# A change to a kernel

A Trainium2 kernel in raw Bass. Each change is traced through the code before it is run; then its result is given, and at the end why.

## The inputs

From the reference program:

~~~python
D_MODEL = 2048
BATCH = 1
SEQ = 256
DEPTH = 2
GRID_W = 64
CTX_LEN = 256
N_MIXERS = 2
N_HEADS = 16
N_KV_HEADS = 4
HEAD_DIM = D_MODEL // N_HEADS
KV_GROUP = N_HEADS // N_KV_HEADS
KV_DIM = N_KV_HEADS * HEAD_DIM
QKV_DIM = D_MODEL + 2 * KV_DIM
ROPE_THETA = 10000.0
Q_BLOCK = 128
N_FOURIER_GROUPS = 8
FOURIER_GROUP_DIM = D_MODEL // N_FOURIER_GROUPS
D_FF = 4 * D_MODEL
N_MOD = 6
EPS = 1e-6
N_ATTN_LAYERS = (DEPTH + N_MIXERS - 1) // N_MIXERS
N_FOURIER_LAYERS = DEPTH // N_MIXERS
kernel_name = "hybrid_gqa_fourier_dit_block"
_drawn_inputs = setup_inputs
def setup_inputs(seed: int = 0) -> dict:
    key = jax.random.key(seed)
    ks = jax.random.split(key, 16)
    f32 = jnp.float32
    def normal(k, shape, std):
        return jax.random.normal(k, shape, f32) * std
    return {
        "x": normal(ks[0], (BATCH, SEQ, D_MODEL), 1.0),
        "c": normal(ks[1], (BATCH, D_MODEL), 1.0),
        "ctx": normal(ks[2], (BATCH, CTX_LEN, D_MODEL), 1.0),
        "c_ctx": normal(ks[3], (D_MODEL,), 1.0),
        "ada_w": normal(ks[4], (DEPTH, D_MODEL, N_MOD * D_MODEL), 0.02),
        "ada_b": normal(ks[5], (DEPTH, N_MOD * D_MODEL), 0.05),
        "norm_mix_g": 1.0 + normal(ks[6], (DEPTH, D_MODEL), 0.02),
        "norm_mlp_g": 1.0 + normal(ks[7], (DEPTH, D_MODEL), 0.02),
        "attn_w_qkv": normal(ks[8], (N_ATTN_LAYERS, D_MODEL, QKV_DIM), D_MODEL ** -0.5),
        "attn_q_norm_g": 1.0 + normal(ks[9], (N_ATTN_LAYERS, HEAD_DIM), 0.02),
        "attn_k_norm_g": 1.0 + normal(ks[10], (N_ATTN_LAYERS, HEAD_DIM), 0.02),
        "attn_w_o": normal(ks[11], (N_ATTN_LAYERS, D_MODEL, D_MODEL), D_MODEL ** -0.5),
        "fourier_w_o": normal(ks[12], (N_FOURIER_LAYERS, D_MODEL, D_MODEL), D_MODEL ** -0.5),
        "mlp_w1": normal(ks[13], (DEPTH, D_MODEL, D_FF), D_MODEL ** -0.5),
        "mlp_w2": normal(ks[14], (DEPTH, D_FF, D_MODEL), D_FF ** -0.5),
        "final_norm_g": 1.0 + normal(ks[15], (D_MODEL,), 0.02),
    }
def setup_inputs(seed=0):
    import zlib
    import numpy as np
    out = dict(_drawn_inputs(seed))
    spreads = {}
    factors = {'norm_mix_g': 8.0,
     'norm_mlp_g': 2.786,
     'attn_q_norm_g': 8.0,
     'attn_k_norm_g': 8.0,
     'final_norm_g': 2.774}
    for name, (base, spread) in spreads.items():
        noise = np.random.default_rng([zlib.crc32(name.encode()), seed]).standard_normal(out[name].shape)
        drawn = base * np.exp(spread * noise) if base else spread * noise
        out[name] = __import__('jax').numpy.asarray(drawn.astype(out[name].dtype))
    for name, factor in factors.items():
        out[name] = (out[name] * factor).astype(out[name].dtype)
    return out
~~~

## The kernel

This version passes the check below. Parts that the changes do not touch are left out, as marked.

~~~python
from contextlib import ExitStack
import numpy as np
import concourse.bass as bass
from concourse import mybir
F32 = mybir.dt.float32
F32R = mybir.dt.float32r
ALU = mybir.AluOpType
ACT = mybir.ActivationFunctionType
AX_X = mybir.AxisListType.X
P = 128
D = 2048
KT = D // P
T = 256
# ... lines 14 to 22 left out
RAW = 3
# ... lines 24 to 75 left out
def folded(v):
    return 32 + sum(len(EARLY_TENSOR[w]) + 1 for w in range(v))
def vector_halves(j):
    return 2 * sum(p <= j for p in EARLY_VECTOR[0] + EARLY_VECTOR[1])
def start_count(n):
    return sum(start_slot(m) == start_slot(n) for m in range(n + 1))
def vector_count(i):
    return sum(start_slot(m) == vector_slot(i) for m in range(32)) + sum(vector_slot(m) == vector_slot(i) for m in range(i + 1))
def summed_before(i):
    return i if i < 16 else i - 32
BLOCKED = (0, 2)
HEADS_AT = (1, 3, 7, 9, 11, 13)
ROTATE_AT = (0, 2, 5, 7, 9, 11)
SQUARES_AT = (0, 1, 2, 3, 4, 5)
WOVEN_SPLITS = (4, 8, 11, 12, 16, 21, 22, 25, 29, 33, 36)
WO_BANKS = (0, 1, 4, 5, 6, 7, 0, 1)
def ops_at(q):
    return tuple((j, 1) for j in range(8)) if q in BLOCKED else ((0, 2), (2, 2), (4, 2), (6, 1), (7, 1))
def ops_before(q):
    return sum(len(ops_at(p)) for p in range(q))
def full_before(q):
    return sum(4 if p in BLOCKED else 7 for p in range(q))
def row_count(v, b):
    return 4 * ROWS[v] + b + 1
def row_full(v):
    return row_count(v, 3)
V_C, V_CC, V_MIX, V_MLP = 0, 16, 32, 64
N_MISC = 96
def layer_block(nc, x, c, ctx_in, c_ctx, ada_w, ada_b, norm_mix_g, norm_mlp_g, w_qkv, q_g, k_g, w_o,
                fourier_w, w1, w2, final_g, ident_in, rope_in, dft_in, out):
    stack = ExitStack()
    base = [(nc.sbuf_base + 31) // 32 * 32]
    def place(name, shape, dt, at):
        return nc.alloc_sbuf_tensor_at(name, shape, dt, offset=at)
    def sb(name, shape, dt=F32):
        at = base[0]
        base[0] += (int(np.prod(shape[1:])) * 4 + 31) // 32 * 32
        return place(name, shape, dt, at)
    x_tm = sb("x_tm", [P, 2, D])
    hh_at = base[0]
    hh = sb("hh", [P, KT, 2, T], F32R)
    xT = place("xT", [P, KT, 2, T], F32, hh_at)[:, :, 1, :]
    h_hi, h_lo = hh[:, :, 0, :], hh[:, :, 1, :]
    shared = base[0]
# ... lines 120 to 131 left out
    mod_col = sb("mod_col", [P, 192])
# ... lines 133 to 135 left out
    ada_rows = sb("ada_rows", [P, 2 * T])
# ... lines 137 to 142 left out
    a_col = sb("a_col", [P, 6, KT])
# ... lines 144 to 153 left out
    hc = place("hc", [P, KT, 2, T], F32R, shared)
    ctxT = place("ctxT", [P, KT, 2, T], F32, shared)[:, :, 1, :]
# ... lines 156 to 170 left out
    kT = place("kT", [P, KV_HEADS, 2 * T], F32, shared)
    qT = place("qT", [P, HEADS, T], F32, shared + 8192)
    probT = place("probT", [P, 2, 4, T], F32, shared + 24576)
    prob = place("prob", [P, 3, 2 * T], F32, shared + 32768)
# ... lines 175 to 178 left out
    u = place("u", [P, FT, T], F32, shared)
    z_hi = place("z_hi", [P, 2, 2, 2, P + 2], F32R, shared)
    z_lo = place("z_lo", [P, 2, 2, 2, P + 2], F32R, shared + 8192)
    dft = place("dft", [P, 2, 3 * T], F32, shared + 16384)
    dft_hi = place("dft_hi", [P, 2, 3 * T], F32R, shared + 22528)
    dft_lo = place("dft_lo", [P, 2, 3 * T], F32R, shared + 28672)
# ... lines 185 to 192 left out
    hT = place("hT", [P, 4, 2, T], F32, shared + 36864)
    xn = place("xn", [P, 2, D], F32, shared + 49152)
    gate_rows = [place("gate_rows0", [P, 512], F32, hh_at + 10 * 2048), place("gate_rows1", [P, 512], F32, shared + 61440)]
    ps = stack.enter_context(nc.psum_tensor("ps", [P, 8, 512], F32))
    def sem(name):
        return stack.enter_context(nc.semaphore(name))
# ... lines 199 to 257 left out
    a_ready = sem("a_ready")
    eps_set = sem("eps_set")
    mod_done = sem("mod_done")
    hhi_ready = sem("hhi_ready")
    h_ready = sem("h_ready")
    dve_step = sem("dve_step")
    score_ready = sem("score_ready")
    max_ready = sem("max_ready")
    exp_ready = sem("exp_ready")
    prob_ready = sem("prob_ready")
    probT_ready = sem("probT_ready")
    probT_out = sem("probT_out")
    pv_ready = sem("pv_ready")
    o_hi_ready = sem("o_hi_ready")
    o_ready = sem("o_ready")
    bank_full = sem("bank_full")
    gated_ready = sem("gated_ready")
    x_blk = sem("x_blk")
    sq_done = sem("sq_done")
    ss_ready = sem("ss_ready")
    root_ready = sem("root_ready")
    xn_ready = sem("xn_ready")
# ... lines 280 to 286 stand in the diff
    u_ready = sem("u_ready")
    uhi_ready = sem("uhi_ready")
    ulo_ready = sem("ulo_ready")
    fin_in = sem("fin_in")
    dft_hi_ready = sem("dft_hi_ready")
    dft_ready = sem("dft_ready")
    z_mm = sem("z_mm")
    zhi_ready = sem("zhi_ready")
    z_ready = sem("z_ready")
    y_mm = sem("y_mm")
    yhi_ready = sem("yhi_ready")
    y_ready = sem("y_ready")
    weighted = sem("weighted")
    inverted = sem("inverted")
    fin_act = sem("fin_act")
    fin_dve = sem("fin_dve")
    out_done = sem("out_done")
    wqkv_v = w_qkv[0].rearrange("(g k p) (b n) -> g b p k n", p=P, k=4, n=512)
    wo_v = w_o[0].rearrange("(q k p) (b n) -> b q p k n", p=P, k=4, n=512)
# ... lines 306 to 320 left out
    def bank_at(q, j):
        if q in BLOCKED:
# ... lines 323 to 326 left out
    def _(sp):
# ... lines 328 to 331 left out
        def load_columns(piece, src):
            if piece >= RAW:
                sp.wait_ge(lo_ready, 2 * (piece - RAW) + 2)
            dst = raw[:, piece % RAW, :, :].rearrange("p h (k n) -> p (h k) n", k=2)
            sp.dma_start(dst, src).then_inc(raw_in[piece % RAW], 16)
# ... lines 337 to 368 left out
        for l in range(2):
# ... lines 370 to 373 left out
            for b in range(16):
# ... lines 375 to 378 left out
                if b == 5:
                    sp.wait_ge(xT_ready, 16 * l + 8)
# ... lines 381 to 396 left out
    def _(pool):
        def load_start(n):
# ... lines 399 to 404 left out
            dst = ring(start_slot(n)).rearrange("p (k c) -> p k c", k=4)
            pool.dma_start(dst, start_v[n // 8, n % 8 // 4, n % 4]).then_inc(ada_in[start_slot(n)], 16)
# ... lines 407 to 459 left out
    def _(act):
# ... lines 461 to 500 left out
        def root_in(st):
            act.wait_ge(xss_ready, st + 1)
            act.activation(rst_in[:, st, 1:2], rst_in[:, st, 0:1], ACT.Sqrt,
                           bias=eps_col[:, 1:2]).then_inc(xroot_ready, 1)
# ... lines 505 to 516 left out
        def shape_first():
            act.wait_ge(a_ready, 1)
            for half in range(2):
                kts = slice(2 * half, 2 * half + 2)
                for kt in range(2 * half, 2 * half + 2):
                    act.activation(xT[:, kt, :], xT[:, kt, :], ACT.Identity, bias=mod_col[:, kt:kt + 1],
                                   scale=a_col[:, 0, kt:kt + 1]).then_inc(mod_done, 1)
                act.wait_ge(mod_done, 2 * half + 2)
                act.activation(h_hi[:, kts, :], xT[:, kts, :], ACT.Copy).then_inc((hhi_first, hhi_ready)[half], 1)
        def shape(g, n):
            src, dst, shift = ((xT, h_hi, mod_col), (ctxT, hc_hi, modc_col))[n]
            act.wait_ge(a_ready, 2 * g + n + 1)
            if g == 0 and n == 1:
                act.wait_ge(ctx_T_out, 8)
            for kt in range(4 * g, 4 * g + 4):
                act.activation(src[:, kt, :], src[:, kt, :], ACT.Identity, bias=shift[:, kt:kt + 1],
                               scale=a_col[:, n, kt:kt + 1]).then_inc(mod_done, 1)
            act.wait_ge(mod_done, 4 * (2 * g + n + 1))
            act.activation(dst[:, 4 * g:4 * g + 4, :], src[:, 4 * g:4 * g + 4, :], ACT.Copy).then_inc(hhi_ready, 1)
# ... lines 536 to 546 left out
        def k_squares():
# ... lines 548 to 551 left out
            act.activation(k_rs[:, :, :], k_ss[:, :, :], ACT.Sqrt, bias=eps_col[:, 0:1]).then_inc(k_root, 1)
# ... lines 553 to 556 left out
        def q_roots(b, n):
            act.wait_ge(head_sq_done, 16 + 8 * (b + n))
            act.activation(q_rs[:, 4 * b:4 * (b + n), :], q_ss[:, 4 * b:4 * (b + n), :], ACT.Sqrt,
                           bias=eps_col[:, 0:1]).then_inc(q_root, 1)
        def heads_out(i, bank):
            act.wait_ge(head_T, i + 1)
            src = ps[:, bank, :].rearrange("p (h t) -> p h t", h=4)
            if i < 4:
                dst = kT[:, :, i * P:(i + 1) * P]
            else:
                b, tt = (i - 4) // 2, i % 2
                dst = qT[:, 4 * b:4 * b + 4, tt * P:(tt + 1) * P]
            act.activation(dst, src, ACT.Copy).then_inc(head_T_out, 1)
# ... lines 570 to 634 left out
        for n in range(38):
            if 2 <= n < 7:
                turned_out(n - 2)
            if n < 32:
# ... lines 639 to 642 left out
                act.activation(prob[:, n % 3, :], ps[:, 4 + n % 2, :], ACT.Exp, bias=nmax[:, n, 1:2],
                               scale=q_rs[:, h, tt:tt + 1], accum_out=nmax[:, n, 2:3]).then_inc(exp_ready, 1)
            if n >= 5 and n % 2 == 1 and n < 37:
# ... lines 646 to 653 left out
                act.activation(h_hi[:, h, :], ps[:, 7, 0:T], ACT.Copy).then_inc(o_hi_ready, 1)
# ... lines 655 to 668 left out
        def square_banks(q, j, n):
            tt, nb, bank = bank_at(q, j)
            op, base = ops_at(q).index((j, n)), ops_before(q)
            act.wait_ge(x_blk, 8 * q + j + n)
            if q in BLOCKED:
# ... lines 674 to 676 left out
            else:
                act.wait_ge(sq_done, base + min(op, 3))
                part, at = op - 2 * tt, 512 * (j % 2) if n == 1 else 0
            if q and part == 0:
                act.wait_ge(root_ready, 2 * (q - 1) + tt + 1)
            act.activation(junk[:, at:at + 512 * n], x_tm[:, tt, 512 * nb:512 * (nb + n)], ACT.Square, scale=D ** -0.5,
                           accum_out=ss[:, 5 * tt + 1 + part:5 * tt + 2 + part]).then_inc(sq_done, 1)
        def root_of(q, tt):
            count, n = ((7, 4), (8, 4))[tt] if q in BLOCKED else ((2, 2), (5, 3))[tt]
            act.wait_ge(sq_done, ops_before(q) + count)
            act.wait_ge(ss_ready, 2 * q + tt + 1)
            act.activation(rstd[:, tt, 1:2], ss[:, 5 * tt + n:5 * tt + n + 1], ACT.Sqrt,
                           bias=rstd[:, tt, 0:1]).then_inc(root_ready, 1)
        def modulate(q, i, bank, shift, gained):
            act.wait_ge(xT_ready, 8 * q + i + 1)
            if i == 0:
                act.wait_ge(a_ready, gained)
            if 8 * q + i >= 4:
# ... lines 695 to 701 stand in the diff
            for b in blocks:
                cols = slice(512 * b, 512 * (b + 1))
                act.activation(y_rows[:, tt, cols], y_rows[:, tt, cols], ACT.Copy, scale=rstd[:, tt, 1:2]).then_inc(fin_act, 1)
        def stage_end(q, next_first):
            if q not in BLOCKED:
                square_banks(q, 0, 2)
                square_banks(q, 2, 2)
                root_of(q, 0)
                if q == 1:
                    act.wait_ge(rows_T, LAID[7] - 5)
                    act.activation(ada_rows[:, :], ps[:, 7, :], ACT.Copy).then_inc(rows_copied, 1)
                if q == 3:
                    scaled(0, range(4))
                square_banks(q, 4, 2)
                square_banks(q, 6, 1)
            else:
                square_banks(q, 6, 1)
                root_of(q, 0)
# ... lines 720 to 733 left out
        for l in range(2):
            if l == 1:
                shift = mod_col[:, 96:112]
                for i in range(2):
                    modulate(1, i, 6 + i % 2, shift, 10)
                row_out(6, range(2, 4), 2)
                for g in range(9):
# ... lines 741 to 746 left out
                    if g + 2 < 8:
                        modulate(1, g + 2, 6 + g % 2, shift, 10)
                    if g >= 1:
                        act.wait_ge(y_mm, g)
                        act.activation(h_hi[:, 2 * g - 2:2 * g, :], ps[:, 4 + (g - 1) % 2, :].rearrange("p (a t) -> p a t", a=2),
                                       ACT.Copy, scale=1.0 / T).then_inc(yhi_ready, 1)
# ... lines 753 to 768 left out
            shift = mod_col[:, 96 * l + 48:96 * l + 64]
            split_hi(first + 2)
            modulate(q, 0, 4, shift, 9 + 2 * l)
            modulate(q, 1, 5, shift, 9 + 2 * l)
            split_hi(first + 3)
            modulate(q, 2, 6, shift, 9 + 2 * l)
            def b_half(blk):
# ... lines 776 to 780 left out
                act.activation(rows, ps[:, bank0:bank0 + 4, T:2 * T], ACT.Copy).then_inc(b_out, 1)
# ... lines 782 to 787 left out
            for s in range(128):
                blk, p = s // 8, s % 8
                if blk == 0 and p < 5:
                    modulate(q, p + 3, 4 + (p + 3) % 4, shift, 9 + 2 * l)
# ... lines 792 to 802 left out
            def u_hi(i):
# ... lines 804 to 808 left out
                act.activation(h_hi[:, slot:slot + 2, :], u[:, 2 * i:2 * i + 2, :], ACT.Copy).then_inc(uhi_ready, 1)
# ... lines 810 to 838 left out
    def _(dve):
        def split_lo(s):
            dve.wait_ge(hi_ready, s + 1)
            hi, lo = w_slot(s)
            nc.vector.tensor_tensor(lo, raw[:, s // 2 % RAW, s % 2, :], hi.bitcast(F32), ALU.subtract).then_inc(lo_ready, 1)
        def ada_step(v, t):
# ... lines 845 to 865 left out
            if t == 0:
                ins = nc.vector.tensor_scalar(sum_of(v)[:, :], ring(slot), col, None, ALU.mult)
            else:
                ins = nc.vector.scalar_tensor_tensor(sum_of(v)[:, :], ring(slot), col, sum_of(v)[:, :],
                                                     ALU.mult, ALU.add)
            ins.then_inc(ada_used, 1)
        def add_bias(v, row):
            dve.wait_ge(ada_used, summed_before(KT * v) + KT)
            dve.wait_ge(bias_in, 16 * (ROWS[v] + 1))
            nc.vector.tensor_tensor(sum_of(v)[0:1, :], sum_of(v)[0:1, :], row[0:1, :], ALU.add).then_inc(biased, 1)
        def gate_add(v, bank):
# ... lines 877 to 879 left out
            nc.vector.tensor_tensor(rows[:, :], ps[:, bank, :], rows[:, :], ALU.add).then_inc(gate_row, 1)
        def take_col(v, bank):
# ... lines 882 to 884 left out
            if v in LAID:
                nc.vector.tensor_tensor(mod_col[:, col:col + 16].rearrange("p (j f) -> p j f", j=4),
                                        ps[:, bank, 0:16].rearrange("p (f j) -> p j f", j=4),
                                        bias_col[:, col:col + 16].rearrange("p (j f) -> p j f", j=4), ALU.add).then_inc(mod_ready, 1)
            else:
                nc.vector.tensor_tensor(mod_col[:, col:col + 16], ps[:, bank, 0:16], bias_col[:, col:col + 16],
                                        ALU.add).then_inc(mod_ready, 1)
        def gain_tm(q, g0, col, v):
# ... lines 893 to 896 left out
            nc.vector.scalar_tensor_tensor(a_col[:, q + 2, :], mod_col[:, col:col + 16], 1.0, misc[:, g0:g0 + KT], ALU.add,
                                           ALU.mult).then_inc(a_ready, 1)
# ... lines 899 to 913 left out
        nc.vector.tensor_tensor(pick[:, :].rearrange("p (h v) -> p h v", h=2), corners[:, 0, :, 0:2], corners[:, 1, :, 0:2],
                                ALU.add).then_inc(pick_ready, 1)
# ... lines 916 to 919 left out
        nc.vector.tensor_tensor(silu[:, :, 0:2], misc[:, 0:32].rearrange("p (a t) -> p t a", a=2),
                                sig[:, :].rearrange("p (a t) -> p t a", a=2), ALU.mult).then_inc(silu_ready, 1)
        def total_in(st):
            dve.wait_ge(xs_done, 4 * st + 4)
            nc.vector.tensor_reduce(rst_in[:, st, 0:1], ss_in[:, 4 * st:4 * st + 4], AX_X, ALU.add).then_inc(xss_ready, 1)
        def normed_in(st):
            src, dst = (x_tm, xn_in) if st < 2 else (c_rows, c_rows)
            dve.wait_ge(xroot_ready, st + 1)
            step(nc.vector.reciprocal(rst_in[:, st, 1:2], rst_in[:, st, 1:2]))
            for b in range(2):
                cols = slice(1024 * b, 1024 * (b + 1))
                nc.vector.tensor_scalar(dst[:, st % 2, cols], src[:, st % 2, cols], rst_in[:, st, 1:2], ROOT_D,
                                        ALU.mult, ALU.mult).then_inc(xn_made, 1)
        def take_mods(g):
# ... lines 934 to 937 left out
            for v, dst in enumerate((mod_col, modc_col)):
                for m in range(2):
                    at = slice(16 * m + 4 * g, 16 * m + 4 * g + 4)
                    nc.vector.tensor_tensor(dst[:, at].rearrange("p (h f) -> p h f", h=2), cols[:, v, m],
                                            bias_col[:, at].rearrange("p (h f) -> p h f", h=2), ALU.add).then_inc(start_mods, 1)
            dve.wait_ge(start_mods, 4 * g + 4)
            for v, dst in enumerate((mod_col, modc_col)):
                nc.vector.scalar_tensor_tensor(a_col[:, v, 4 * g:4 * g + 4], dst[:, 16 + 4 * g:20 + 4 * g], 1.0,
                                               misc[:, V_MIX + 4 * g:V_MIX + 4 * g + 4], ALU.add, ALU.mult).then_inc(a_ready, 1)
        def lower_first(half):
            kts = slice(2 * half, 2 * half + 2)
            dve.wait_ge((hhi_first, hhi_ready)[half], 1)
            nc.vector.tensor_tensor(h_lo[:, kts, :], xT[:, kts, :], h_hi[:, kts, :].bitcast(F32),
                                    ALU.subtract).then_inc((h_first, h_ready)[half], 1)
        def lower(g, n):
            src, hi, lo = ((xT, h_hi, h_lo), (ctxT, hc_hi, hc_lo))[n]
            kts = slice(4 * g, 4 * g + 4)
            dve.wait_ge(hhi_ready, 2 * g + n + 1)
            nc.vector.tensor_tensor(lo[:, kts, :], src[:, kts, :], hi[:, kts, :].bitcast(F32),
                                    ALU.subtract).then_inc(h_ready, 1)
        def add_product(r):
            p, cb, tt = product_at(r)
            dve.wait_ge(prod_done, r + 1)
            nc.vector.tensor_tensor(accumulator(cb, tt), ps[:, product_bank(r), :], accumulator(cb, tt), ALU.add).then_inc(acc_add, 1)
        def tables():
            dve.wait_ge(rope_in_sem, 48)
            for qk in range(2):
                g = gains[:, qk:qk + 1, :]
                nc.vector.tensor_tensor(tab[:, qk, 0], rope[:, 0], g.to_broadcast([P, 2, HD]), ALU.mult).then_inc(tab_ready, 1)
                pair = g.rearrange("p a (i e) -> p a i e", e=2)
                sin = rope[:, 1].rearrange("p t (i e) -> p t i e", e=2)
                dst = tab[:, qk, 1].rearrange("p t (i e) -> p t i e", e=2)
                for e in range(2):
                    nc.vector.tensor_tensor(dst[:, :, :, e], sin[:, :, :, e], pair[:, :, :, 1 - e].to_broadcast([P, 2, HD // 2]),
                                            ALU.mult).then_inc(tab_ready, 1)
            dve.wait_ge(tab_ready, 6)
        def rotate(flat, qk, tt, slot):
# ... lines 975 to 978 left out
            for e in range(2):
                nc.vector.tensor_tensor(out[:, :, :, e], pairs[:, :, :, 1 - e], sin[:, :, :, e].to_broadcast([P, 4, HD // 2]),
                                        ALU.mult).then_inc(turn_done, 1)
            rotated[0] += 2
            dve.wait_ge(turn_done, rotated[0])
            step(nc.vector.tensor_tensor(src, src, tab[:, qk, 0, tt:tt + 1, :].to_broadcast([P, 4, HD]), ALU.mult))
            return nc.vector.tensor_tensor(flat, flat, turned[:, slot, :], ALU.add)
        rotated = [0]
        def k_epilogue(tt):
            if tt == 0:
                dve.wait_ge(k_root, 1)
                step(nc.vector.reciprocal(k_rs[:, :, :], k_rs[:, :, :]))
                step(nc.vector.tensor_scalar(k_rs[:, :, :], k_rs[:, :, :], ROOT_HD, None, ALU.mult))
# ... lines 992 to 995 left out
            else:
                step(nc.vector.tensor_tensor(k4, k4, gains[:, 1:2, :].to_broadcast([P, 4, HD]), ALU.mult))
            nc.vector.tensor_tensor(k4, k4, k_rs[:, tt, :].unsqueeze(2).to_broadcast([P, 4, HD]), ALU.mult).then_inc(epi_done, 1)
# ... lines 999 to 1011 left out
        for i, (dst, w) in enumerate(((bias_col[:, 0:96], 96), (bias_col[:, 96:192], 96), (misc[:, 32:96], 64))):
            dve.wait_ge(vec_T, 3)
            nc.vector.tensor_copy(dst, ps[:, 7, i * P:i * P + w]).then_inc(vec_ready, 1)
# ... lines 1015 to 1066 left out
        def early_sum(j, half):
            slot, v = vector_slot(16 + j), j // KT
            cols = slice(1024 * half, 1024 * (half + 1))
            dst, col = (spare[7], ada_sum)[v][:, cols], silu[:, j % KT, 0:1]
# ... lines 1071 to 1076 left out
            if first:
                ins = nc.vector.tensor_scalar(dst, ring(slot)[:, cols], col, None, ALU.mult)
            else:
                dve.wait_ge(early_used, vector_halves(j) - 2)
                ins = nc.vector.scalar_tensor_tensor(dst, ring(slot)[:, cols], col, dst, ALU.mult, ALU.add)
            ins.then_inc(early_used, 1)
        def take_early(v):
            dve.wait_ge(col_mm, 4 + v)
            cols = slice(48 + 16 * (v - 1), 64 + 16 * (v - 1))
            nc.vector.tensor_tensor(mod_col[:, cols].rearrange("p (j f) -> p j f", j=4),
                                    ps[:, 2, 0:16].rearrange("p (f j) -> p j f", j=4),
                                    bias_col[:, cols].rearrange("p (j f) -> p j f", j=4), ALU.add).then_inc(early_ready, 1)
        for n in range(38):
            if n < 32:
# ... lines 1091 to 1093 left out
                nc.vector.scalar_tensor_tensor(nmax[:, n, 1:2], nmax[:, n, 0:1], -1.0, q_rs[:, h, tt:tt + 1], ALU.mult,
                                               ALU.mult).then_inc(max_ready, 1)
            m = n - 1
            if 0 <= m < 32:
                dve.wait_ge(exp_ready, m + 1)
                step(nc.vector.reciprocal(nmax[:, m, 3:4], nmax[:, m, 2:3]))
                nc.vector.tensor_scalar(prob[:, m % 3, :], prob[:, m % 3, :], nmax[:, m, 3:4], None, ALU.mult).then_inc(prob_ready, 1)
# ... lines 1101 to 1108 left out
            if n >= 5 and n % 2 == 1 and n < 37:
                h = (n - 5) // 2
                dve.wait_ge(o_hi_ready, h + 1)
                nc.vector.tensor_tensor(h_lo[:, h, :], ps[:, 7, 0:T], h_hi[:, h, :].bitcast(F32), ALU.subtract).then_inc(o_ready, 1)
# ... lines 1113 to 1124 left out
        def gate_banks(q, j, n):
            tt, nb, bank = bank_at(q, j)
            cols = slice(512 * nb, 512 * (nb + n))
            last, op = j + n - 1, ops_at(q).index((j, n))
            if q in BLOCKED and tt == 0:
                dve.wait_ge(bank_full, full_before(q) + j // 2 + 1)
            elif q in BLOCKED:
# ... lines 1132 to 1141 left out
            buf = gated[:, op % 2, 0:512 * n]
            nc.vector.tensor_tensor(buf.rearrange("p (a t) -> p a t", a=n), ps[:, bank:bank + n, :],
                                    (ada_sum if q == 2 else g_row)[:, cols].rearrange("p (a t) -> p a t", a=n), ALU.mult).then_inc(gated_ready, 1)
            dve.wait_ge(gated_ready, ops_before(q) + op + 1)
            nc.vector.tensor_tensor(x_tm[:, tt, cols], x_tm[:, tt, cols], buf, ALU.add).then_inc(x_blk, n)
        def total(q, tt):
            count, n = ((6, 4), (6, 4))[tt] if q in BLOCKED else ((1, 2), (4, 3))[tt]
            dve.wait_ge(sq_done, ops_before(q) + count)
            nc.vector.tensor_reduce(rstd[:, tt, 0:1], ss[:, 5 * tt:5 * tt + n], AX_X, ALU.add).then_inc(ss_ready, 1)
        def invert(q, tt):
            dve.wait_ge(root_ready, 2 * q + tt + 1)
            ins = nc.vector.reciprocal(rstd[:, tt, 1:2], rstd[:, tt, 1:2])
            if q == 3:
                ins.then_inc(inverted, 1)
                dve.wait_ge(inverted, tt + 1)
            else:
                step(ins)
        def normed(q, tt, b):
            cols = slice(512 * b, 512 * (b + 1))
            nc.vector.tensor_scalar(xn[:, tt, cols], x_tm[:, tt, cols], rstd[:, tt, 1:2], None, ALU.mult).then_inc(xn_ready, 1)
        def h_split(q, i):
            c0 = 8 * q + i
            dve.wait_ge(hT_ready, 2 * c0 + 2)
            nc.vector.tensor_copy(h_hi[:, 2 * i:2 * i + 2, :], hT[:, i % 4]).then_inc(h16_ready, 1)
# ... lines 1166 to 1184 stand in the diff
            gate_banks(q, 0, 2)
            if q == 3:
                weigh(0, 0, 2)
            gate_banks(q, 2, 2)
            if q == 3:
                weigh(0, 2, 2)
            total(q, 0)
            invert(q, 0)
            if q == 1:
                for b in range(4):
                    normed(q, 0, b)
            gate_banks(q, 4, 2)
            if q == 3:
                weigh(1, 0, 2)
            else:
                take_col(7, 7)
            gate_banks(q, 6, 1)
            if q == 3:
# ... lines 1203 to 1208 left out
            if q == 1:
                for b in range(4):
                    normed(q, 1, b)
            else:
                dve.wait_ge(weighted, 5)
                for b in range(2):
                    cols = slice(512 * b, 512 * (b + 1))
                    nc.vector.tensor_scalar(y_rows[:, 1, cols], y_rows[:, 1, cols], rstd[:, 1, 1:2], None,
                                            ALU.mult).then_inc(fin_dve, 1)
        def weigh(tt, b, n):
# ... lines 1219 to 1222 left out
            nc.vector.tensor_tensor(y_rows[:, tt, cols], x_tm[:, tt, cols], late_row[:, cols], ALU.mult).then_inc(weighted, 1)
        for l in range(2):
            if l == 1:
                h_split(1, 0)
                h_split(1, 1)
                for g in range(9):
                    if g < 8:
                        for nt in range(2):
                            dve.wait_ge(zhi_ready, 2 * g + nt + 1)
                            nc.vector.tensor_tensor(z_lo[:, g % 2, nt], z_bank(g, nt), z_hi[:, g % 2, nt].bitcast(F32),
                                                    ALU.subtract).then_inc(z_ready, 1)
                    if g + 2 < 8:
                        h_split(1, g + 2)
                    if g >= 1:
                        dve.wait_ge(yhi_ready, g)
                        nc.vector.scalar_tensor_tensor(h_lo[:, 2 * g - 2:2 * g, :],
                                                       ps[:, 4 + (g - 1) % 2, :].rearrange("p (a t) -> p a t", a=2), 1.0 / T,
                                                       h_hi[:, 2 * g - 2:2 * g, :].bitcast(F32),
                                                       ALU.mult, ALU.subtract).then_inc(y_ready, 1)
# ... lines 1242 to 1253 left out
                    if i in (1, 2, 9, 10, 17, 18):
                        gate_banks(0, i // 8 * 2 + (i - 1) % 2, 1)
            else:
                ada_step(v, 3)
                ada_step(v, 4)
                for s in range(28):
                    if s in FOURIER_STEPS:
                        ada_step(v, 5 + FOURIER_STEPS.index(s))
                    split_lo(first + s + LOOKAHEAD)
                    if s % 8 in (1, 2) and s >= 8:
                        gate_banks(2, (s // 8 - 1) * 2 + (s - 1) % 2, 1)
            q = 2 * l
            def scales():
                if l == 0:
                    take_early(2)
                    gain_tm(0, V_MLP, 64, 2)
                else:
                    take_col(v, 2)
# ... lines 1272 to 1278 stand in the diff
            h_split(q, 2)
            split_lo(first + 3)
            def add_halves(blk):
                bank0 = 4 * (blk % 2)
                rows = u[:, 4 * blk:4 * blk + 4, :]
                dve.wait_ge(b_out, 16 * l + blk + 1)
                nc.vector.tensor_tensor(rows, ps[:, bank0:bank0 + 4, 0:T], rows, ALU.add).then_inc(ab_ready, 1)
            sums = step_slices(l)
            for s in range(128):
                blk, p = s // 8, s % 8
                if blk == 0 and p < 5:
                    h_split(q, p + 3)
                if blk and p == 0:
                    add_halves(blk - 1)
                if s < 124:
                    split_lo(first + s + LOOKAHEAD)
                if s in sums:
                    ada_step(*sums[s])
# ... lines 1297 to 1303 left out
            def u_lo(i):
                slot = 2 * (i % 8)
                dve.wait_ge(uhi_ready, 32 * l + i + 1)
                nc.vector.tensor_tensor(h_lo[:, slot:slot + 2, :], u[:, 2 * i:2 * i + 2, :],
                                        h_hi[:, slot:slot + 2, :].bitcast(F32), ALU.subtract).then_inc(ulo_ready, 1)
# ... lines 1309 to 1315 left out
            for s in range(124):
# ... lines 1317 to 1319 left out
                if l == 0 and s == 104:
                    dve.wait_ge(dft_hi_ready, 1)
                    nc.vector.tensor_tensor(dft_lo[:, :, :], dft[:, :, :], dft_hi[:, :, :].bitcast(F32),
                                            ALU.subtract).then_inc(dft_ready, 1)
# ... lines 1324 to 1331 left out
    def _(pe):
        mm = nc.tensor.matmul
        def three(dst, w_h, w_l, m_h, m_l, start, stop):
            mm(dst, w_h, m_h, start=start, stop=False, skip_group_check=True)
            mm(dst, w_h, m_l, start=False, stop=False, skip_group_check=True)
            return mm(dst, w_l, m_h, start=False, stop=stop, skip_group_check=True)
        def tile_out(bank0, j):
            return ps[:, bank0 + j // 2, (j % 2) * T:(j % 2 + 1) * T]
        def product(r):
# ... lines 1341 to 1350 left out
            hi, lo = (h_hi, h_lo) if tt < 2 else (hc_hi, hc_lo)
# ... lines 1352 to 1356 left out
            for k in range(4):
                sl, kt, w = 2 * p + k // 2, 4 * g + k, slice(512 * (k % 2), 512 * (k % 2 + 1))
# ... lines 1359 to 1361 left out
                ins = three(ps[:, product_bank(r), :], hi[:, kt, tok], lo[:, kt, tok], w_hi[:, sl % SPLIT, w], w_lo[:, sl % SPLIT, w],
                            k == 0, k == 3)
            ins.then_inc(prod_done, 1)
        def ada_piece(n):
# ... lines 1366 to 1372 left out
            for k in range(4):
                for h in range(2):
                    j = 32 * (2 * (k % 2) + h)
                    ins = mm(ps[j:j + 32, ADA_BANK[g], m * T:(m + 1) * T], silu[:, 4 * q + k, :], w[:, k, h, :],
# ... lines 1377 to 1407 left out
        def turn_heads(i, bank):
# ... lines 1409 to 1414 left out
            for h in range(4):
                ins = nc.tensor.transpose(ps[:, bank, h * P:(h + 1) * P], src[:, h * HD:(h + 1) * HD], ident[:, :])
            ins.then_inc(head_T, 1)
        def block_unit(q, j, k):
            tt, b, bank = bank_at(q, j)
# ... lines 1420 to 1422 left out
            ins = three(ps[:, bank, :], h_hi[:, k, tok], h_lo[:, k, tok], w_hi[:, s % SPLIT, w], w_lo[:, s % SPLIT, w], k == 0,
# ... lines 1424 to 1435 left out
        def turn_col(v, bank):
            pe.wait_ge(ada_used, summed_before(KT * v) + KT)
            for f in range(KT):
                ins = mm(ps[:, bank, f:f + 1], sum_of(v)[:, f * P:(f + 1) * P], ones[:, 0:1], start=True, stop=True)
            ins.then_inc(col_T, 1)
        def lay_rows(v, bank):
            pe.wait_ge(ada_used, summed_before(KT * v) + KT)
            for j in range(4):
                ins = mm(ps[32 * j:32 * j + 32, bank, :], ones[:, 0:32], sum_of(v)[:, 512 * j:512 * (j + 1)], start=True, stop=True,
                         skip_group_check=True)
            ins.then_inc(rows_T, 1)
        def pick_cols(v, bank):
            pe.wait_ge(rows_copied, LAID[v] + 1)
            heads = ident[:, :].rearrange("p (j r) -> p j r", r=32)[:, :, 0]
            for f in range(4):
                ins = mm(ps[:, bank, 4 * f:4 * f + 4], ada_rows[:, f * P:(f + 1) * P], heads, start=True, stop=True)
            ins.then_inc(col_T, 1)
        def lay_gate(v, bank):
            pe.wait_ge(ada_used, summed_before(KT * v) + KT)
            for j in range(4):
                ins = mm(ps[32 * j:32 * j + 32, bank, :], ones[:, 0:32], sum_of(v)[:, 512 * j:512 * (j + 1)], start=True, stop=True,
# ... lines 1457 to 1464 left out
        def rows_bank(s, k, tt, nb, start, stop, frees=0):
            tok, cols = slice(tt * P, (tt + 1) * P), slice(512 * (nb % 2), 512 * (nb % 2 + 1))
            hi, lo = w_slot(s)
            ins = mm(bank_of(tt, nb), h_hi[:, k % KT, tok], hi[:, cols], start=start, stop=False)
            if frees:
                ins.then_inc(slice_done, frees)
            mm(bank_of(tt, nb), h_hi[:, k % KT, tok], lo[:, cols], start=False, stop=False)
            return mm(bank_of(tt, nb), h_lo[:, k % KT, tok], hi[:, cols], start=False, stop=stop)
# ... lines 1473 to 1489 left out
                        ins = rows_bank(first + half, 0, tt, nb, True, False)
                    if tt == 0:
                        ins.then_inc(slice_done, 1)
        def rows_last(first, tt, nb):
            for k in range(FT - 4, FT):
                s = first + 2 * k + nb // 2
                pe.wait_ge(lo_ready, s + 1)
                ins = rows_bank(s, k, tt, nb, False, k == FT - 1, 4 if tt == 1 and nb == 2 and k == FT - 4 else 0)
            ins.then_inc(*((slice_done, 4) if tt == 1 and nb == 3 else (bank_full, 1)))
        def turn_x(q, tt, i, bank, wait_bank=None):
            pe.wait_ge(xn_ready, 8 * min(q, 2) + 4 * tt + i // 2 + 1)
            for k in range(2):
                f = 2 * i + k
                ins = nc.tensor.transpose(ps[:, bank, k * T + tt * P:k * T + (tt + 1) * P], xn[:, tt, f * P:(f + 1) * P], ident[:, :])
            if tt == 1:
                ins.then_inc(xT_ready, 1)
        def up_slice(l, blk, p):
            s = 2 * P_UP[l] + 8 * blk + p
# ... lines 1508 to 1513 stand in the diff
                    mm(ps[:, bank, :].rearrange("p (a t) -> p a t", a=2), w_hi[:, s % SPLIT, w], hh[:, k, :, :], start=(k == 0), stop=False,
                       skip_group_check=True)
                    ins = mm(ps[:, bank, 0:T], w_lo[:, s % SPLIT, w], h_hi[:, k, :], start=False, stop=(k == KT - 1),
                             skip_group_check=True)
            ins.then_inc(slice_done, 1)
        pe.wait_ge(c_in, 48)
        nc.tensor.transpose(ps[:, 0, 0:32], vec_rows[0:32, 3, :], ident[0:32, 0:32]).then_inc(c_T, 1)
        pe.wait_ge(silu_ready, 1)
        pe.wait_ge(ones_set, 1)
        for n in range(4):
            ada_piece(n)
        for i in range(8):
            pe.wait_ge(xn_made, 3 + i // 4)
            if i >= 4:
                pe.wait_ge(x_T_out, i - 3)
            for k in range(2):
                for tt in range(2):
                    f = 2 * i + k
                    ins = nc.tensor.transpose(ps[:, i % 4, k * T + tt * P:k * T + (tt + 1) * P], xn_in[:, tt, f * P:(f + 1) * P],
# ... lines 1533 to 1541 left out
        def turn_ctx(i):
# ... lines 1543 to 1547 left out
            for k in range(2):
                for tt in range(2):
                    f = 2 * i + k
                    ins = nc.tensor.transpose(ps[:, 5 + 2 * (i % 2), k * T + tt * P:k * T + (tt + 1) * P], c_rows[:, tt, f * P:(f + 1) * P],
# ... lines 1552 to 1594 left out
        for n in range(38):
# ... lines 1596 to 1633 left out
            if n >= 4 and n % 2 == 0 and n < 36:
# ... lines 1635 to 1642 left out
                for st in range(4):
                    ins = mm(ps[:, 7, 0:T], v_acc[:, st, (h // 4) * HD:(h // 4 + 1) * HD], probT[:, h % 2, st, :], start=(st == 0),
# ... lines 1645 to 1651 left out
        for l in range(2):
            q = 2 * l
            if l == 1:
                def half_dft(part, k):
                    return part[:, k, 0:2 * T].rearrange("p (a n) -> p a n", a=2)[:, :, 0:P + 2]
                def channels(z, g, nt, cs, ct):
                    return z[:, g % 2, nt, cs, ct:ct + P]
                def stage1(g):
                    pe.wait_ge(hl_ready, 8 + g + 1)
                    if g >= 2:
                        pe.wait_ge(z_ready, 2 * g - 2)
                    for nt in range(2):
                        tok = slice(nt * P, (nt + 1) * P)
                        for k in range(2):
                            ins = three(z_bank(g, nt), h_hi[:, 2 * g + k, tok], h_lo[:, 2 * g + k, tok], half_dft(dft_hi, k),
                                        half_dft(dft_lo, k), k == 0, k == 1)
                        ins.then_inc(z_mm, 1)
                def stage2(g):
                    pe.wait_ge(z_ready, 2 * g + 2)
                    if g == 0:
                        pe.wait_ge(row_ready, row_full(6))
                    if g >= 2:
                        pe.wait_ge(y_ready, g - 1)
                    for ct in range(2):
                        for cs in range(2):
                            for nt in range(2):
                                r0 = (0, 2 * T)[cs] if ct == 0 else cs * T
                                ins = three(ps[:, 4 + g % 2, ct * T:(ct + 1) * T], channels(z_hi, g, nt, cs, ct),
                                            channels(z_lo, g, nt, cs, ct), dft_hi[:, nt, r0:r0 + T], dft_lo[:, nt, r0:r0 + T],
                                            ct == 0 and cs == 0 and nt == 0, cs == 1 and nt == 1)
                    ins.then_inc(y_mm, 1)
                def turn_pair(i):
                    if i >= 2:
                        pe.wait_ge(hT_ready, 2 * (8 + i - 2) + 2)
                    for tt in range(2):
                        turn_x(1, tt, i, 6 + i % 2)
                pe.wait_ge(x_blk, 8 + 6)
                turn_row(6, range(2), 0)
                turn_row(6, range(2, 4), 2)
                pe.wait_ge(mod_ready, COLS[7] + 1)
                for tt in range(2):
                    for i in range(2):
                        turn_x(1, tt, i, 6 + i)
                pe.wait_ge(row_ready, row_count(6, 1))
                pe.wait_ge(dft_ready, 1)
                pe.wait_ge(x_blk, 8 + 8)
                stage1(0)
                for g in range(8):
                    if g + 2 < 8:
                        turn_pair(g + 2)
                    if g + 1 < 8:
                        stage1(g + 1)
                    stage2(g)
            if l == 0:
                pe.wait_ge(exp_ready, 32)
                for b in (1, 2):
                    for k in range(KT):
                        for tt in range(2):
                            block_unit(0, 2 * b + tt, k)
                        if b == 1 and k in (1, 5):
                            early_piece(29 + k // 2)
                pe.wait_ge(x_blk, 2)
                block_last(0)
            else:
                first = 2 * P_WO[l]
                pe.wait_ge(z_ready, 16)
                pe.wait_ge(y_ready, 8)
                pe.wait_ge(hT_ready, 2 * (8 + 8))
                for b in range(3):
                    for k in range(KT):
                        for tt in range(2):
                            block_unit(2, 2 * b + tt, k)
                block_last(2)
            def turn_pair(i):
                if i >= 4:
                    pe.wait_ge(hT_ready, 2 * (8 * q + i - 4) + 2)
                for tt in range(2):
                    turn_x(q, tt, i, 4 + i % 4)
            if l == 0:
                early_fold(2)
            else:
                lay_rows(8, 2)
            pe.wait_ge(x_blk, 8 * q + 6)
            for i in range(4):
                turn_x(q, 0, i, 4 + i)
            if l == 0:
                early_cols(2)
            else:
                pick_cols(8, 2)
            for i in range(4):
                turn_x(q, 1, i, 4 + i)
            if l == 0:
                pe.wait_ge(early_ready, 2)
            else:
                pe.wait_ge(mod_ready, COLS[8] + 1)
            pe.wait_ge(x_blk, 8 * q + 8)
            for blk in range(16):
                if blk == 1:
                    pe.wait_ge(hT_ready, 2 * (8 * q + 8))
                if blk >= 2:
                    pe.wait_ge(ab_ready, 16 * l + blk - 1)
                for t in range(8 * blk - 8, 8 * blk):
                    if turns(l).get(t) in GATES:
                        pe.wait_ge(gate_row, GATES[turns(l)[t]] + 1)
                for p in range(8):
# ... lines 1757 to 1763 stand in the diff
                        pe.wait_ge(ab_ready, 16 * l + blk)
                        if t in GATES:
                            lay_gate(t, 4 * ((blk + 1) % 2))
                        else:
                            lay_rows(t, 4 * ((blk + 1) % 2))
                    t = picks(l).get(8 * blk + p)
                    if t is not None:
                        pick_cols(t, 4 * ((blk + 1) % 2))
                if l == 0 and blk in (5, 15):
                    pe.wait_ge(mod_ready, COLS[(3, 5)[blk // 15]] + 1)
            first = 2 * P_DOWN[l]
            rows_first(l, first)
            for k in range(1, FT - 4):
                for half in range(2):
                    if half == 0 and k % 2 == 0:
                        pe.wait_ge(ulo_ready, 32 * l + k // 2 + 1)
                    rows_slice(first, k, half)
            pe.wait_ge(ulo_ready, 32 * l + 32)
# ... lines 1782 to 1790 left out
def constants():
# ... lines 1792 to 1794 left out
    tok = np.arange(T)
# ... lines 1796 to 1800 left out
    k = np.outer(np.arange(T), np.arange(T)) % T
    th = 2.0 * np.pi * k / T
# ... lines 1803 to 1806 left out
def kernel(**inputs):
# ... lines 1808 to 1813 left out
    for name in _INS:
        a = inputs[name]
        if name == "fourier_w_o":
            a = a.reshape(1, D // T, 2, P, D)
# ... lines 1818 to 1824 left out
    args.append(nc.dram_tensor("out_0", (1, T, D), _mybir.dt.float32, kind="ExternalOutput").ap())
# ... lines 1826 to 1828 left out
~~~

## The check

Each version is built for the chip and then run in the instruction-level simulator with its race detector on. The run must end, and the outputs must be finite and agree with the reference within bounds. A version can fail by a data race, a semaphore race, a deadlock, NaN or inf, wrong values, a read of memory that it has not written, or a refusal by the build. The simulator fills memory that was never written with NaN and refuses most reads of bytes that still belong to an earlier tile. The race detector takes semaphore waits and drains, with what follows from them, as order. Queue order serves between TensorE's matmuls and transposes, except in the row-tile case below; on another engine it does not order a compute instruction's write after an earlier compute instruction's read, whatever the distance. It also counts as data races, when nothing orders them, two engines on one PSUM bank and 32-partition quadrant, reads included; two matmuls from different row tiles of one tiling mode into one bank and quadrant; and two Pool instructions in which different Q7 cores both read or both write the same 16 partitions, the cores being counted from each operand's start partition. A wait on an engine's compute instruction covers its earlier compute instructions. Most reads of SBUF or PSUM bytes last written under another tensor's name are refused, padding included.

## Change 1, to the kernel above

~~~diff
--- before.py
+++ after.py
@@ -280,7 +280,9 @@
     xT_ready = sem("xT_ready")
     hT_ready = sem("hT_ready")
     h16_ready = sem("h16_ready")
+    h16_first = sem("h16_first")
     hl_ready = sem("hl_ready")
+    hl_first = sem("hl_first")
     b_out = sem("b_out")
     ab_ready = sem("ab_ready")
     relu_ready = sem("relu_ready")
@@ -695,7 +697,8 @@
                 act.wait_ge(hl_ready, 8 * q + i - 3)
             for k in range(2):
                 kt = 2 * i + k
-                act.activation(hT[:, i % 4, k, :], ps[:, bank, k * T:(k + 1) * T], ACT.Identity, bias=shift[:, kt:kt + 1],
+                dst = h_hi[:, kt, :] if i == 0 and q in BLOCKED else hT[:, i % 4, k, :]
+                act.activation(dst, ps[:, bank, k * T:(k + 1) * T], ACT.Identity, bias=shift[:, kt:kt + 1],
                                scale=a_col[:, q + 2, kt:kt + 1]).then_inc(hT_ready, 1)
         def scaled(tt, blocks):
             act.wait_ge(inverted, tt + 1)
@@ -1166,19 +1169,33 @@
             dve.wait_ge(h16_ready, c0 + 1)
             nc.vector.tensor_tensor(h_lo[:, 2 * i:2 * i + 2, :], hT[:, i % 4], h_hi[:, 2 * i:2 * i + 2, :].bitcast(F32),
                                     ALU.subtract).then_inc(hl_ready, 1)
+        def first_tile(q):
+            shift = mod_col[:, 48 * q + 48:48 * q + 64]
+            dve.wait_ge(xT_ready, 8 * q + 1)
+            dve.wait_ge(a_ready, 9 + q)
+            for k in range(2):
+                nc.vector.tensor_scalar(hT[:, 0, k, :], ps[:, 4, k * T:(k + 1) * T], a_col[:, q + 2, k:k + 1], shift[:, k:k + 1],
+                                        ALU.mult, ALU.add).then_inc(h16_first if k == 0 else h16_ready, 1)
+                dve.wait_ge(h16_first if k == 0 else h16_ready, q // 2 + 1 if k == 0 else 8 * q + 1)
+                dve.wait_ge(hT_ready, 16 * q + k + 1)
+                nc.vector.tensor_tensor(h_lo[:, k, :], hT[:, 0, k, :], h_hi[:, k, :].bitcast(F32),
+                                        ALU.subtract).then_inc(hl_first if k == 0 else hl_ready, 1)
         def stage_end(q, next_first, middle=None):
             if q in BLOCKED:
                 total(q, 0)
                 total(q, 1)
                 gate_banks(q, 6, 1)
                 invert(q, 0)
-                for b in range(4):
-                    normed(q, 0, b)
+                normed(q, 0, 0)
+                normed(q, 0, 1)
                 split_lo(next_first)
                 gate_banks(q, 7, 1)
+                normed(q, 0, 2)
+                normed(q, 0, 3)
                 invert(q, 1)
                 normed(q, 1, 0)
                 middle()
+                first_tile(q)
                 for b in range(1, 4):
                     normed(q, 1, b)
                 return
@@ -1272,7 +1289,6 @@
                     gain_tm(2, V_MLP + KT, 160, 8)
             stage_end(q, 2 * P_UP[l], scales)
             first = 2 * P_UP[l]
-            h_split(q, 0)
             split_lo(first + 1)
             h_split(q, 1)
             split_lo(first + 2)
@@ -1508,6 +1524,8 @@
             pe.wait_ge(lo_ready, s + 1)
             for a in range(2):
                 k = 2 * p + a
+                if blk == 0 and p == 0:
+                    pe.wait_ge((hl_first, hl_ready)[a], (l + 1, 16 * l + 1)[a])
                 for j in range(4):
                     bank = 4 * (blk % 2) + j
                     w = slice(512 * a + P * j, 512 * a + P * (j + 1))
@@ -1757,7 +1775,8 @@
                     if blk == 0:
                         if 1 <= p < 5:
                             turn_pair(p + 3)
-                        pe.wait_ge(hl_ready, 8 * q + p + 1)
+                        if p:
+                            pe.wait_ge(hl_ready, 8 * q + p + 1)
                     up_slice(l, blk, p)
                     t = turns(l).get(8 * blk + p)
                     if t is not None:
~~~

### Trace

1. Hunks in order.
- New semaphores `h16_first`, `hl_first`.
- ACT `modulate`: for i == 0 and q in (0, 2) the result goes to `h_hi[:, kt, :]` (F32R, kt = 0, 1) instead of `hT[:, 0, k, :]`. It still reads `ps[:, bank, ...]` and increments `hT_ready`.
- DVE `first_tile(q)`: reads `ps[:, 4, k*T:(k+1)*T]`, `a_col[:, q+2]`, `mod_col`; writes `hT[:, 0, k]`, `h_lo[:, k]`; uses `xT_ready`, `a_ready`, `h16_first`, `h16_ready`, `hT_ready`, `hl_first`, `hl_ready`.
- DVE `stage_end`: `normed(q, 0, 2)` and `normed(q, 0, 3)` move after `gate_banks(q, 7, 1)`; `first_tile(q)` comes before `normed(q, 1, 1..3)`.
- DVE `h_split(q, 0)` is removed for q = 0, 2.
- PE `up_slice`: at blk 0, p 0, waits on `hl_first` / `hl_ready` per a.
- PE loop: the `hl_ready` wait is skipped for p = 0.

2. Counts. The removed `h_split(q, 0)` gave one `h16_ready` and one `hl_ready`, with waits `hT_ready >= 16q+2` and `h16_ready >= 8q+1`. `first_tile` at k = 1 gives one of each, so totals stay 8 per q. `h16_first` reaches 1 at q = 0 and 2 at q = 2; the wait is `q // 2 + 1` = 1, 2. `hl_first` is waited at `l + 1` = 1, 2, `hl_ready` at `16*l + 1` = 1, 17 = 8q+1. `hT_ready` waits are 1, 2 (q = 0) and 33, 34 (q = 2), the two activations of `modulate(q, 0, ...)`. All counts match.

3. Operands. `48*q + 48` gives 48:64 for q = 0 and 144:160 for q = 2, equal to ACT's `96*l + 48`. `a_ready >= 9 + q` is 9, 11, equal to `9 + 2*l`; `middle()` raises it through `gain_tm` just before, and the wait orders the read of `a_col`. The `tensor_scalar` has one PSUM tensor input and two fp32 pointer scalars of one dtype, which VectorE allows. ACT already writes F32R `h_hi` in `shape`. h_hi is the rounded ACT value and h_lo is the DVE value minus h_hi, so the sum stays the DVE value to rounding.

4. Can `first_tile` deadlock? It waits `xT_ready >= 8q+1`, raised by `turn_x(q, 1, 0, 4)`. PE order for q = 0: `x_blk >= 6`, then `turn_x(0, 0, i)` for i = 0..3 waits `xn_ready >= i//2 + 1` = 1, 1, 2, 2, met by `normed(0,0,0)` and `normed(0,0,1)`. Then `early_cols(2)` serves `take_early(2)` in `middle()`. `turn_x(0, 1, 0)` waits `xn_ready >= 5`; `normed(0, 1, 0)` is still the fifth increment, since the four tt = 0 calls keep their order. It is issued before `first_tile`, so `xT_ready` reaches 1. PE then goes on to i = 1 (needs 5, met) and stops at i = 2 (needs 6) until DVE leaves `first_tile`. For q = 2 the same values are shifted by 16.

5. `first_tile` also waits `hT_ready`, so ACT must reach `modulate(q, 0, 4, ...)`. Before it stand ACT's `stage_end` and `split_hi(first + 2)`. The latter's body and the tail of ACT's `stage_end` are left out; whether they need a DVE step now placed after `first_tile` cannot be settled from the printed lines. DVE has issued `split_lo(next_first)` by then, and `invert(q, 1)` has consumed the last root.

6. PSUM bank 4: who reads it after `xT_ready = 8q+1`? ACT: `modulate(q, 0, 4, shift, 9 + 2*l)` waits `act.wait_ge(xT_ready, 8*q + i + 1)` and `act.wait_ge(a_ready, gained)`, then for q = 2 `hl_ready >= 13`, long met. It reads `ps[:, 4, 0:256]` (k = 0) and `ps[:, 4, 256:512]` (k = 1) on all 128 partitions. DVE: `first_tile` waits `xT_ready >= 8q+1` and `a_ready >= 9+q`, the same two values, then reads `ps[:, 4, 0:256]` at k = 0.

7. Is either read ordered after the other? For q = 0:
- DVE k = 0 read: preceded only by `xT_ready >= 1`, `a_ready >= 9`. The wait `hT_ready >= 1` comes after this `tensor_scalar`, in front of the subtraction. So it is not after ACT's k = 0 read.
- ACT k = 0 read: its waits are on PE's `xT_ready` and DVE's `a_ready`, whose ninth increment comes from `gain_tm`, issued before `first_tile`. ACT does not wait on `h16_first`. `xT_ready = 1` follows from `xn_ready = 5`, also earlier than `first_tile`. An unseen wait in `split_hi(first + 2)` on a DVE step after this read would need one that exists before the `hT_ready` wait; the only increment there is `h16_first`, which the diff shows DVE alone waiting on.
- DVE k = 1 read: it follows `hT_ready >= 1`, so it is after ACT's k = 0 read, but `hT_ready >= 2` is waited only afterwards. ACT's k = 1 read has no wait between it and k = 0. These two are unordered as well.

Both engines therefore read bank 4, all four quadrants, with nothing between them. The Trainium skill, PSUM — Partial Sum Buffer, states that a ScalarE read and a VectorE read on one bank and quadrant collide, whether the columns are the same or disjoint, and the check counts this pair as a data race, reads included. Before the change DVE took this tile only from SBUF `hT`.

8. Remaining places. The overwrite of bank 4 by `turn_pair(4)` comes at blk 0, p = 1, after `up_slice(l, 0, 0)` has waited `hl_ready >= 16l+1`, which follows both DVE reads; `hT_ready >= 16q+2` covers ACT's. That write is ordered.

9. `hT[:, 0]`: DVE now writes it; ACT rewrites it at i = 4 after `hl_ready >= 8q+1`, the k = 1 subtraction, which covers the earlier DVE reads. The DVE read after its own write is closed by the `h16_first` / `h16_ready` waits. For q = 2 the previous readers of slot 0 are DVE's `h_split(1, 4)`; `xT_ready >= 17` follows PE's earlier `hl_ready` wait in `stage1(7)`, which orders them.

10. `h_hi[:, 0:2]` written by ACT: the last earlier readers are PE's `block_unit` matmuls, issued before the transposes that raise `xT_ready`; a wait on that instruction covers them. PE's new reads of `hh[:, 0]` follow `hl_first`, which follows `hT_ready >= 16q+1`; `hh[:, 1]` follows `hl_ready`, after `hT_ready >= 16q+2`. The moved `normed(q, 0, 2..3)` read tt = 0 columns, while `gate_banks(q, 7, 1)` has its `bank_at` mapping left out; the calls list op 7 with tt = 1 work.

11. Weighing. Counts, operands and SBUF orderings close. The unordered ACT and DVE reads of bank 4 in steps 6 and 7 hold on every schedule, since no semaphore links them, and are met first at q = 0 in the opening `tensor_scalar` of `first_tile`, before its `hT_ready` wait, or at ACT's matching read. A stall through the unseen `split_hi` waits is only possible and ranks below. The forecast is a PSUM bank conflict reported as a data race.

Verdict before the run: it fails with a data race (chance of passing: 4 in 100).

### Result

The version failed with a data race.

~~~text
PsumBankConflict: PSUM bank conflict (core 0): DVE READ(ps) and the earlier Activation READ(ps) both use PSUM bank 4, partitions 0-31, and nothing orders them: the earlier instruction is Activation instruction #338 and engine DVE is only synchronized with Activation instructions through #336.
Prior Instruction I-2031 : ACT Activation wait:S[a_ready]>=9 out=[dt.float32r@hh_50_set:[[8192, 128], [1, 256]]] in=[dt.float32@ps_set+2048:[[4096, 128], [1, 256]], dt.float32@mod_col_61_set+48:[[192, 128], [1, 1]], dt.float32@a_col_72_set+32:[[96, 128], [1, 1]], 0] func=ActivationFunctionType.Identity  update:S[hT_ready]++1
Current Instruction I-5185 : DVE TensorScalarPtr wait:S[a_ready]>=9 out=[dt.float32@hT_119_set:[[2048, 128], [1, 256]]] in=[dt.float32@ps_set+2048:[[4096, 128], [1, 256]], dt.float32@a_col_72_set+32:[[96, 128], [1, 1]], dt.float32@mod_col_61_set+48:[[192, 128], [1, 1]]] op0=AluOpType.mult reverse0=False op1=AluOpType.add reverse1=False apply_transpose=False is_tensor_scalar_addr=False is_scalar_tensor_tensor=False is_tensor_tensor_scan=False negate_second_output=False  update:S[h16_first]++1
~~~

## Trying a fix

Steps 6 and 7 found it: I-5185, the k = 0 `tensor_scalar` of `first_tile(0)`, reads bank 4 unordered with ACT's k = 0 read I-2031, instruction #338. DVE knows ACT only through #336. Both DVE reads must follow both ACT reads: `hT_ready >= 16 * q + 2` beforehand.

~~~diff
--- before.py
+++ after.py
@@ -1174,9 +1174,9 @@
             dve.wait_ge(xT_ready, 8 * q + 1)
             dve.wait_ge(a_ready, 9 + q)
+            dve.wait_ge(hT_ready, 16 * q + 2)
             for k in range(2):
                 nc.vector.tensor_scalar(hT[:, 0, k, :], ps[:, 4, k * T:(k + 1) * T], a_col[:, q + 2, k:k + 1], shift[:, k:k + 1],
                                         ALU.mult, ALU.add).then_inc(h16_first if k == 0 else h16_ready, 1)
                 dve.wait_ge(h16_first if k == 0 else h16_ready, q // 2 + 1 if k == 0 else 8 * q + 1)
-                dve.wait_ge(hT_ready, 16 * q + k + 1)
                 nc.vector.tensor_tensor(h_lo[:, k, :], hT[:, 0, k, :], h_hi[:, k, :].bitcast(F32),
                                         ALU.subtract).then_inc(hl_first if k == 0 else hl_ready, 1)
~~~

With `hT_ready` at 2 and 34 before the loop, DVE reads bank 4 after both ACT activations, and the `h_hi` reads stay covered. PE rewrites bank 4 only after `hl_ready`. ACT needs no increment from `first_tile` for these activations, and the old `h_split(q, 0)` waited for the same counts, so a deadlock is unlikely. The remaining risk is a fault in left-out lines that the first one hid. Chance of passing: 88 in 100.

The patched version passed the check.

The run confirms that waiting for `hT_ready` at 16q + 2 before the loop removes the conflict; the patched version was not run on a chip. The patch cures the fault, putting both VectorE reads of bank 4 after both ScalarE reads. It gives up the overlap of the two engines' work on this tile and keeps the rest of the change. The rule does not itself require that VectorE read second, as the try has it: it asks only that each VectorE read be ordered against each ScalarE read, in either direction. The wait and the removed line were not tested apart.

## Why change 1 failed

The rule comes from the message and from the Trainium skill, PSUM — Partial Sum Buffer: two engines on one bank and quadrant collide, reads and disjoint columns included. Before the change DVE took this tile from SBUF `hT` in `h_split`, which left ACT as the only reader of the shaped tile's bank. A chip would be harmed when the reads overlap: that page gives error status 1004 and wrong read data.

The trace in hindsight. Step 7 decided it, and the message names its first pair. Step 5 rested on the left-out `split_hi` body and the tail of ACT's `stage_end`; the patched version ran to its end, so neither stalls on a DVE step behind `first_tile` at q = 0 or q = 2. Step 10's remark on `gate_banks(q, 7, 1)` rested on the left-out `bank_at`; the patched version keeps that reordering and passed. The unordered k = 1 reads that step 7 also found were not reached in the failing run. The patched version orders them too, since DVE's wait now covers both activations.

To carry over. When a change adds a VectorE read of a PSUM bank and quadrant that ScalarE also reads or writes, check that waits, directly or through another engine, put one access after the other, and that they stand before the second access itself, not merely before a later instruction. Sharing the producer's wait orders neither reader against the other, and disjoint columns do not help.
